# A change to a kernel

A Trainium2 kernel in raw Bass. Each change is traced through the code before it is run; then its result is given, and at the end why.

## The inputs

From the reference program:

~~~python
D_MODEL = 1024
BATCH = 1
SEQ = 256
DEPTH = 1
MEM_LEN = 256
EPS = 1e-6
S5_WIDTH = 512
S5_GROUP = 16
S5_GROUPS = S5_WIDTH // S5_GROUP
S5_STATE = 64
SGU_WIDTH = 1024
SGU_HEADS = 8
SGU_HEAD_DIM = SGU_WIDTH // SGU_HEADS
CHUNK = 128
XATTN_HEADS = 4
XATTN_HEAD_DIM = D_MODEL // XATTN_HEADS
D_FF = ((8 * D_MODEL // 3 + 255) // 256) * 256
OFF_U = S5_WIDTH
OFF_V = OFF_U + SGU_WIDTH
OFF_GA = OFF_V + SGU_WIDTH
OFF_GB = OFF_GA + D_MODEL
IN_COLS = OFF_GB + D_MODEL
DEPTH_2 = 2
HEAD_DIM = 64
NA_HEADS = 8
NA_WIDTH = NA_HEADS * HEAD_DIM
GRID_W = 64
NA_KH_MAX = 8
NA_KW = 16
NA_QCOLS = 16
NA_KCOLS = NA_QCOLS + NA_KW
SW_HEADS = 8
SW_KV_HEADS = 2
SW_GROUP = SW_HEADS // SW_KV_HEADS
SW_WIDTH = SW_HEADS * HEAD_DIM
SW_KV_WIDTH = SW_KV_HEADS * HEAD_DIM
SW_WINDOW = 128
SW_BLOCK = 128
ROT_DIM = HEAD_DIM // 4
ROPE_THETA = 500000.0
OFF_QNA = NA_WIDTH
OFF_KNA = 2 * NA_WIDTH
OFF_VNA = 3 * NA_WIDTH
OFF_QSW = OFF_VNA + SW_WIDTH
OFF_KSW = OFF_QSW + SW_KV_WIDTH
def setup_inputs(seed=0):
    out = dict(first_inputs(seed))
    for name, value in second_inputs(seed + 1).items():
        if name != "x":
            out[name + "_2"] = value
    return out
def setup_inputs(seed=0):
    import zlib
    import numpy as np
    out = dict(_drawn_inputs(seed))
    spreads = {}
    factors = {'mix_norm_g': 4.813,
     's5_lam_re': 64.0,
     's5_lam_im': 25.248,
     's5_log_step': 28.939,
     's5_b_re': 40.496,
     's5_b_im': 40.928,
     's5_c_re': 40.96,
     's5_c_im': 40.208,
     'sgu_ln_g': 8.0,
     'sgu_ln_b': 8.0,
     'sgu_bias': 7.67,
     'xattn_norm_g': 8.0,
     'mem_norm_g': 8.0,
     'ffn_norm_g': 4.039,
     'final_norm_g': 2.759,
     'emb_ln_g_2': 2.87,
     'emb_ln_b_2': 2.811,
     'b_gate_2': 8.0,
     'na_rpb_2': 8.0,
     'sw_sink_2': 8.0,
     'w_branch_na_2': 3.361,
     'w_branch_sw_2': 4.879,
     'w_out_2': 2.759}
    for name, (base, spread) in spreads.items():
        noise = np.random.default_rng([zlib.crc32(name.encode()), seed]).standard_normal(out[name].shape)
        drawn = base * np.exp(spread * noise) if base else spread * noise
        out[name] = __import__('jax').numpy.asarray(drawn.astype(out[name].dtype))
    for name, factor in factors.items():
        out[name] = (out[name] * factor).astype(out[name].dtype)
    return out
~~~

## The kernel

This version passes the check below. Parts that the changes do not touch are left out, as marked.

~~~python
from contextlib import ExitStack
import numpy as np
import concourse.bass as bass
from concourse import mybir
P = 128
TOK = 256
TB = TOK // P
D = 1024
KD = D // P
SLOTS = 7
CHUNK_F = 2048
BANKS = 8
BF = 512
ALU = mybir.AluOpType
ACT = mybir.ActivationFunctionType
F32 = mybir.dt.float32
I32 = mybir.dt.int32
AX_X = mybir.AxisListType.X
S5_G, S5_P, S5_C = 32, 64, 16
PAIRS = S5_G // 2
BLK = 2 * PAIRS
FF_STEPS = 2816 // 256
MOE_E = 8
MOE_PER = 3584 // 256
MOE_STEPS = MOE_E * MOE_PER
ALPHA = 4.0 ** 0.25
EPS = 1e-6
LN_EPS = 1e-5
XSCALE = 256.0 ** -0.5
HSCALE = 64.0 ** -0.5
NORMS = ("x", "mem", "zv", "xattn", "ffn", "final", "emb", "ln1_0", "ln2_0", "ln1_1", "ln2_1")
def ffn_chunks(name, steps):
    out = [("k8", name + "_gate", 0), ("k8", name + "_up", 0)]
    for s in range(1, steps):
        out += [("k8", name + "_gate", s), ("k8", name + "_up", s), ("k2", name + "_down", s - 1)]
    return out + [("k2", name + "_down", steps - 1)]
def plan_chunks():
    c = [("k8", "w_in", i) for i in range(18)]
    c += [("k8", "w_k", i) for i in range(4)] + [("k8", "w_v", i) for i in range(4)]
    c += [("k8", "w_proj_b", i) for i in range(4)]
    c += [("k4", "s5_w_glu", 0)] + [("k4", "w_proj_a", i) for i in range(2)]
    c += [("k8", w, i) for w in ("w_out", "w_q", "w_xo") for i in range(4)]
    c += ffn_chunks("ffn", FF_STEPS)
    for layer in range(2):
        c += [("k8", f"w_in_{layer}", i) for i in range(17)]
        c += [("k4", f"w_na_{layer}", i) for i in range(2)] + [("k4", f"w_sw_{layer}", i) for i in range(2)]
        c += [("k8", f"w_out_{layer}", i) for i in range(4)]
        c += ffn_chunks("dense", FF_STEPS) if layer == 0 else ffn_chunks("moe", MOE_STEPS)
    return c
def plan_units():
    u = []
    def add(name, n):
        u.extend((name, i) for i in range(n))
    add("t_x", 4)
    add("t_mem", 4)
    add("xa", 2)
    add("zv", 4)
    add("t_b", 4)
    add("bu", BLK)
    add("zu", 4)
    add("ga", 4)
    add("gb", 4)
    add("k", 4)
    add("v", 4)
    add("sgu", 4)
    add("pb", 4)
    add("y", 4)
    add("glu", 2)
    add("pa", 4)
    add("out", 4)
    add("t_xattn", 4)
    add("q", 4)
    attention_units(u, "x", 4)
    add("xo", 4)
    add("t_ffn", 4)
    for m in range(2):
        add(f"t_in{m}", 4)
        add(f"projb{m}", 5)
        add(f"qk{m}", 4)
        add(f"ga{m}", 4)
        add(f"t_sw{m}", 3)
        add(f"gb{m}", 4)
        attention_units(u, f"na{m}", 8)
        attention_units(u, f"sw{m}", 8)
        add(f"bna{m}", 4)
        add(f"bsw{m}", 4)
        add(f"out{m}", 4)
        add(f"t_mid{m}", 4)
    add("router", 1)
    add("cb", 4)
    return u
def attention_units(u, name, heads):
    for i in range(heads + 2):
        if i < heads:
            u.append((name + "_s", i))
        if 0 <= i - 1 < heads:
            u.append((name + "_t", i - 1))
        if 0 <= i - 2 < heads:
            u.append((name + "_o", i - 2))
CHUNKS = plan_chunks()
CHUNK_AT = {c: n for n, c in enumerate(CHUNKS)}
UNITS = plan_units()
UNIT_AT = {u: n for n, u in enumerate(UNITS)}
assert len(CHUNKS) % SLOTS == 0 and len(CHUNK_AT) == len(CHUNKS) and len(UNIT_AT) == len(UNITS)
def build(nc, a, out, stop=None):
    with ExitStack() as ctx:
        def sb(name, shape, dt=F32):
            return ctx.enter_context(nc.sbuf_tensor(name, shape, dt))
        def sem(name):
            return ctx.enter_context(nc.semaphore(name))
        ring = sb("ring", [P, SLOTS, CHUNK_F])
        big = sb("big", [P, 16384])
# ... lines 113 to 117 left out
        r_ga = sb("r_ga", [P, 2048])
        r_gb = sb("r_gb", [P, 2048])
        r_k = sb("r_k", [P, 2048])
        r_v = sb("r_v", [P, 2048])
        uT = sb("uT", [P, 4, TOK])
        sguT = sb("sguT", [P, 8, P])
        ident = sb("ident", [P, P])
# ... lines 125 to 139 left out
        rsum = sb("rsum", [P, 2, TB])
        esink = sb("esink", [P, 2, TB])
        rt = sb("rt", [P, 12, TB, 8])
        ones = sb("ones", [P, P])
        psum = ctx.enter_context(nc.psum_tensor("psum", [P, BANKS, BF], F32))
        def view(region, lo, size, pat, **kw):
            return region[:, lo:lo + size].rearrange(pat, **kw)
# ... lines 147 to 163 left out
        v_t = view(r_v, 0, 2048, "p (b d) -> p b d", b=TB)
        ygT = memT[:, 0:4, :]
        yaT = memT[:, 4:8, :]
        sbias = sb("sbias", [1, 8 * P])
        prob = view(r_zv, 0, 1024, "p (n b m) -> p n b m", n=2, b=TB)
        probT = view(r_zv, 1024, 1024, "p (n b l) -> p n b l", n=2, b=TB)
        logit = uT[:, :, :].rearrange("p a t -> p (a t)").rearrange("p (n b m) -> p n b m", n=2, b=TB)
        qT = zuT
        oT = xT
        silu = view(r_zu, 0, 1024, "p (n m) -> p n m", n=2)
        hT = view(r_zu, 1024, 1024, "p (n j t) -> p n j t", n=2, j=2)
        comb = view(r_ga, 0, 2048, "p (e t) -> p e t", e=MOE_E)
        cdiag = view(r_v, 0, 2048, "p (n m) -> p n m", m=P)
        nabias = [view(big, 4096 * m, 4096, "p (h b m) -> p h b m", h=8, b=TB) for m in range(2)]
        bc = view(big, 8192, 7168, "p (n d) -> p n d", d=D)
        swmask = big[:, 15360:15872].rearrange("p (b m) -> p b m", b=TB)
        rope = big[:, 15872:15904].rearrange("p (b c f) -> p b c f", b=TB, c=2)
        wr = big[:, 15904:15968].rearrange("p (k e) -> p k e", e=8)
        qk_t = view(r_gb, 0, 1536, "p (b d) -> p b d", b=TB)
        rtmp = view(r_zv, 0, 2048, "p (n b m) -> p n b m", n=8, b=TB)
        qnT = view(r_zu, 0, 1024, "p (k t) -> p k t", t=TOK)
        knT = view(r_zu, 1024, 1024, "p (k t) -> p k t", t=TOK)
# ... lines 186 to 191 left out
        slot_full = [sem(f"slot_full{i}") for i in range(SLOTS)]
        chunk_used = sem("chunk_used")
        bank_full = [sem(f"bank_full{i}") for i in range(BANKS)]
        bank_free = [sem(f"bank_free{i}") for i in range(BANKS)]
        loads = {n: sem("ld_" + n) for n in (
            "x", "mem", "ident", "gains", "prm", "b", "lnv", "sgu", "sbias", "s5d", "cw", "bgate", "sink",
            "nab", "bc0", "bcn", "consts")}
# ... lines 199 to 216 left out
        g_full = sem("gate_full")
        u_full = sem("up_full")
        silu_ready = sem("silu_ready")
        hT_ready = sem("hT_ready")
        moe_scaled = sem("moe_scaled")
        down_done = sem("down_done")
        acc_free = sem("acc_free")
        qk_roped = sem("qk_roped")
        rexp_in = sem("rexp_in")
        rexp_out = sem("rexp_out")
        diag_ready = sem("diag_ready")
        ones_ready = sem("ones_ready")
        out_ready = sem("out_ready")
        stored = sem("stored")
        def bank(u):
            return psum[:, UNIT_AT[u] % BANKS, :]
        def open_unit(pe, u):
            n = UNIT_AT[u]
            if n >= BANKS:
                pe.wait_ge(bank_free[n % BANKS], n // BANKS)
        def close_unit(last, u):
            last.then_inc(bank_full[UNIT_AT[u] % BANKS], 1)
        def take_unit(eng, u):
            n = UNIT_AT[u]
            eng.wait_ge(bank_full[n % BANKS], n // BANKS + 1)
        def free_unit(last, u):
            last.then_inc(bank_free[UNIT_AT[u] % BANKS], 1)
        def evacuated(eng, u):
            n = UNIT_AT[u]
            eng.wait_ge(bank_free[n % BANKS], n // BANKS + 1)
        def halves(ap):
            return ap.rearrange("p (b c) -> p b c", b=2)
# ... lines 249 to 256 left out
        def sink_col(m, i):
            head = i // 2 + 4 * (i % 2)
            return sink[:, m, head:head + 1]
        block = ctx.enter_context(nc.Block())
        @block.sync
        def _(sp):
            for j in range(SLOTS):
                sp.dma_start(ring[:, j, :], a["stream"][j, :, :]).then_inc(slot_full[j], 16)
            with sp.Fori(1, len(CHUNKS) // SLOTS) as r:
                for j in range(SLOTS):
                    sp.wait_ge(chunk_used, r * SLOTS - SLOTS + j + 1)
                    sp.dma_start(ring[:, j, :], a["stream"][bass.ds(r * SLOTS + j, 1), :, :]
                                 .rearrange("a p f -> (a p) f")).then_inc(slot_full[j], 16)
        @block.gpsimd
        def _(pool):
            for q in range(4):
                take_unit(pool, ("y", q))
            for m in range(2):
                pool.dma_start(nabias[m], a["na_bias"][m]).then_inc(loads["nab"], 16)
            for n in range(7):
                pool.dma_start(bc[:, n, :], a["bc"][n:n + 1, :].to_broadcast([P, D])).then_inc(loads["bc0"], 16)
            pool.dma_start(swmask, a["sw_mask"]).then_inc(loads["consts"], 16)
            pool.dma_start(rope, a["rope"]).then_inc(loads["consts"], 16)
            pool.dma_start(wr, a["router"]).then_inc(loads["consts"], 16)
            for n in range(4):
                pool.wait_ge(xn_ready, 5 + n // 2)
                pool.dma_start(bc[:, 3 + n, :], a["bc"][7 + n:8 + n, :].to_broadcast([P, D])
                               ).then_inc(loads["bcn"], 16)
        @block.tensor
        def _(pe):
            def weights(c):
                n = CHUNK_AT[c]
                pe.wait_ge(slot_full[n % SLOTS], 16 * (n // SLOTS + 1))
                k = {"k8": KD, "k4": 4, "k2": 2}[c[0]]
                return ring[:, n % SLOTS, :].rearrange("p (k c) -> p k c", k=k)
            def release(first, chunk):
                if CHUNK_AT[chunk] > 0:
                    first.then_inc(chunk_used, 1)
# ... lines 295 to 372 left out
            def gate_up(name, s):
                for o, part, full in ((0, "_gate", g_full), (1, "_up", u_full)):
                    product_gu(2 * (s % 2) + o, weights(("k8", name + part, s)), full)
            def product_gu(b, w, full):
                for j in range(2):
                    for k in range(KD):
                        last = nc.tensor.matmul(psum[:, b, j * TOK:(j + 1) * TOK], w[:, k, j * P:(j + 1) * P],
                                                xT[:, k, :], start=(k == 0), stop=(k == KD - 1))
                        if j == k == 0:
                            last.then_inc(chunk_used, 1)
                last.then_inc(full, 1)
            def down(s, w, first, final):
                for k in range(2):
                    for b in range(TB):
                        for c in range(2):
                            last = nc.tensor.matmul(psum[:, 4 + 2 * b + c, :], hT[:, s % 2, k, b * P:(b + 1) * P],
                                                    w[:, k, c * 512:(c + 1) * 512],
                                                    start=(first and k == 0), stop=(final and k == 1),
                                                    skip_group_check=True)
                            if k == b == c == 0:
                                last.then_inc(chunk_used, 1)
                last.then_inc(down_done, 1)
            def all_banks_free(next_unit):
                n = next_unit
                for b in range(BANKS):
                    used = (n - b + BANKS - 1) // BANKS
                    if used > 0:
                        pe.wait_ge(bank_free[b], used)
            def ffn(name, steps, next_unit):
                f0 = ff0[name]
                all_banks_free(next_unit)
                for s in range(steps + 1):
                    if s < steps:
                        if s >= 2:
                            pe.wait_ge(hT_ready, f0 + s - 1)
                        gate_up(name, s)
                    if s >= 1:
                        pe.wait_ge(hT_ready, f0 + s)
                        down(s - 1, weights(("k2", name + "_down", s - 1)), s == 1, s == steps)
# ... lines 412 to 548 left out
                evacuated(pe, (f"t_mid{m}", 3))
                if m == 0:
                    ffn("dense", FF_STEPS, UNIT_AT[("t_in1", 0)])
            pe.wait_ge(loads["consts"], 48)
            open_unit(pe, ("router", 0))
            for b in range(TB):
                for k in range(KD):
                    last = nc.tensor.matmul(bank(("router", 0))[:, b * 8:(b + 1) * 8], xT[:, k, b * P:(b + 1) * P],
                                            wr[:, k, :], start=(k == 0), stop=(k == KD - 1))
            close_unit(last, ("router", 0))
            pe.wait_ge(diag_ready, 1)
            for u in range(4):
                open_unit(pe, ("cb", u))
                for n in range(4):
                    last = nc.tensor.matmul(bank(("cb", u))[:, n * P:(n + 1) * P], ones[:, :],
                                            cdiag[:, 4 * u + n, :], start=True, stop=True)
                close_unit(last, ("cb", u))
            all_banks_free(len(UNITS))
            f0 = ff0["moe"]
            c0 = CHUNK_AT[("k8", "moe_gate", 0)]
            assert c0 % SLOTS == 0
            gate_up("moe", 0)
            def moe_step(par, n, rnd, hr, first):
                if not first:
                    pe.wait_ge(hT_ready, hr - 1)
                for o, full in ((0, g_full), (1, u_full)):
                    pe.wait_ge(slot_full[(n + o) % SLOTS], rnd(n + o))
                    product_gu(2 * par + o, ring[:, (n + o) % SLOTS, :].rearrange("p (k c) -> p k c", k=KD), full)
                pe.wait_ge(hT_ready, hr)
                pe.wait_ge(slot_full[(n + 2) % SLOTS], rnd(n + 2))
                down(1 - par, ring[:, (n + 2) % SLOTS, :].rearrange("p (k c) -> p k c", k=2), first, False)
            r0 = c0 // SLOTS
            moe_step(1, 2, lambda n: 16 * (r0 + n // SLOTS + 1), f0 + 1, True)
            turns = (MOE_STEPS - 2) // 14
            with pe.Fori(0, turns) as t:
                for i in range(14):
                    moe_step(i % 2, 5 + 3 * i, lambda n: t * (16 * 6) + 16 * (r0 + n // SLOTS + 1),
                             t * 14 + (f0 + 2 + i), False)
            for s in range(2 + 14 * turns, MOE_STEPS):
                moe_step(s % 2, 3 * s - 1, lambda n: 16 * (r0 + n // SLOTS + 1), f0 + s, False)
            pe.wait_ge(hT_ready, f0 + MOE_STEPS)
            down(MOE_STEPS - 1, weights(("k2", "moe_down", MOE_STEPS - 1)), False, True)
        @block.scalar
        def _(act):
            def load(dst, src, name):
                act.dma_start(dst, src).then_inc(loads[name], 16)
# ... lines 595 to 599 left out
            load(b_raw, a["s5_b"], "b")
            load(ln_v, a["sgu_ln"].rearrange("(o a) d -> o a d", o=1).to_broadcast([P, 2, D]), "lnv")
            load(sguT[:, :, :], a["sgu_w"], "sgu")
            load(sbias[:, :], a["sgu_bias"], "sbias")
            load(s5d[:, :], a["s5_d"], "s5d")
            load(bgate[:, :, :], a["b_gate"], "bgate")
            load(sink[:, :, :], a["sink"].rearrange("(o a) d -> o a d", o=1).to_broadcast([P, 2, 8]), "sink")
            stds = [0]
            def std():
                stds[0] += 1
                act.wait_ge(var_ready, stds[0])
                nc.scalar.activation(sd[:, :], ve[:, :], ACT.Sqrt).then_inc(std_ready, 1)
# ... lines 612 to 623 left out
            def out_of(u, dst, func):
                take_unit(act, u)
                free_unit(nc.scalar.activation(dst, halves(bank(u)), func), u)
# ... lines 627 to 692 left out
                out_of(("k", i), kT[:, 2 * i:2 * i + 2, :], ACT.Copy)
            for i in range(4):
                out_of(("v", i), v_t[:, :, i * 256:(i + 1) * 256], ACT.Copy)
            for q in range(4):
                evacuated(act, ("y", q))
                nc.scalar.activation(ygT[:, q, :], ygT[:, q, :], ACT.Gelu_apprx_tanh).then_inc(yg_ready, 1)
            for i in range(2):
# ... lines 700 to 753 left out
                    std()
            act.wait_ge(rexp_in, 1)
            nc.scalar.activation(rt[:, 8, :, 0], rt[:, 7, :, 0], ACT.Exp).then_inc(rexp_out, 1)
            for u in range(4):
                out_of(("cb", u), comb[:, 2 * u:2 * u + 2, :], ACT.Copy)
            f0 = ff0["moe"]
            for s in range(2):
                act.wait_ge(g_full, f0 + s + 1)
                nc.scalar.activation(silu[:, s, :], psum[:, 2 * s, :], ACT.Silu).then_inc(silu_ready, 1)
            with act.Fori(1, MOE_STEPS // 2) as t:
                for s in range(2):
                    act.wait_ge(g_full, t * 2 + (f0 + s + 1))
                    act.wait_ge(hT_ready, t * 2 + (f0 + s - 1))
                    nc.scalar.activation(silu[:, s, :], psum[:, 2 * s, :], ACT.Silu).then_inc(silu_ready, 1)
            std()
            act.wait_ge(out_ready, 1)
            act.dma_start(out.rearrange("a (b p) d -> p (a b) d", p=P), h[:, :, :]).then_inc(stored, 16)
            act.wait_ge(stored, 16)
        @block.vector
        def _(dve):
            V = nc.vector
            steps = [0]
            def link(ins):
                steps[0] += 1
                ins.then_inc(dve_step, 1)
                dve.wait_ge(dve_step, steps[0])
# ... lines 780 to 797 left out
            def scaled(dst, src, ready):
                for b in range(TB):
                    last = V.tensor_scalar(dst[:, b, :], src[:, b, :], rstd[:, b:b + 1], None, ALU.mult)
                last.then_inc(ready, 1)
            def layer_norm(x, g, b_, eps):
                stats(x, False, eps)
                for b in range(TB):
                    last = V.tensor_scalar(x[:, b, :], x[:, b, :], mv[:, b, 0:1], rstd[:, b:b + 1],
                                           ALU.subtract, ALU.mult)
                link(last)
                for b in range(TB):
                    last = V.tensor_tensor(x[:, b, :], x[:, b, :], g, ALU.mult)
                link(last)
                for b in range(TB):
                    last = V.tensor_tensor(x[:, b, :], x[:, b, :], b_, ALU.add)
                return last
# ... lines 814 to 862 left out
                    V.tensor_tensor(hT[:, s % 2, :, :], halves(silu[:, s % 2, :]), halves(psum[:, 2 * (s % 2) + 1, :]),
                                    ALU.mult).then_inc(hT_ready, 1)
            def add_sums(n, alpha=None):
                dve.wait_ge(down_done, (FF_STEPS, 2 * FF_STEPS, 2 * FF_STEPS + MOE_STEPS)[n - 1])
                for b in range(TB):
                    for c in range(2):
                        hs = h[:, b, c * 512:(c + 1) * 512]
                        acc = psum[:, 4 + 2 * b + c, :]
                        if alpha is None:
                            last = V.tensor_tensor(hs, hs, acc, ALU.add)
                        else:
                            last = V.scalar_tensor_tensor(hs, hs, alpha, acc, ALU.mult, ALU.add)
                last.then_inc(acc_free, 1)
                dve.wait_ge(acc_free, n)
# ... lines 877 to 884 left out
            LR, LI, LS, STEP, X, KF, R, H, KI, ER = range(10)
            ANG, KA, MAG, NR, ARE, AIM, CRE, CIM, T1, T2 = 12, 10, 11, 13, 14, 15, 16, 17, 18, 19
            SN, SH = 20, 21
# ... lines 888 to 970 left out
                    def at(o):
                        return states[:, bass.ds(t * per + (j + o), 1), :, :].rearrange("p a r k -> p (a r) k")
# ... lines 973 to 1034 left out
            layer_norm(h, bc[:, 1, :], bc[:, 2, :], LN_EPS).then_inc(xn_ready, 1)
            dve.wait_ge(xn_ready, 4)
            dve.wait_ge(loads["nab"], 32)
            dve.wait_ge(loads["consts"], 48)
            dve.wait_ge(loads["sink"], 16)
            for m in range(2):
                evacuated(dve, (f"projb{m}", 4))
# ... lines 1042 to 1103 left out
            link(V.tensor_scalar(den, ex, 1.0, None, ALU.add))
            link(V.reciprocal(w1, den))
            link(V.tensor_tensor(w2, ex, w1, ALU.mult))
            V.tensor_tensor(f1, f1, w1.to_broadcast([P, TB, 8]), ALU.mult)
            link(V.tensor_tensor(f2, f2, w2.to_broadcast([P, TB, 8]), ALU.mult))
            link(V.tensor_tensor(f1, f1, f2, ALU.add))
            for e in range(MOE_E):
                for b in range(TB):
                    last = V.tensor_scalar(cdiag[:, 2 * e + b, :], ident[:, :], f1[:, b, e:e + 1], None, ALU.mult)
            last.then_inc(diag_ready, 1)
            f0 = ff0["moe"]
            evacuated(dve, ("cb", 3))
            def moe_mul(s, n, e_comb, first):
                dve.wait_ge(silu_ready, n + 1)
                sl = halves(silu[:, s % 2, :])
                V.tensor_tensor(sl, sl, e_comb, ALU.mult).then_inc(moe_scaled, 1)
                dve.wait_ge(u_full, n + 1)
                if not first:
                    dve.wait_ge(down_done, n - 1)
                dve.wait_ge(moe_scaled, n - f0 + 1)
                V.tensor_tensor(hT[:, s % 2, :, :], sl, halves(psum[:, 2 * (s % 2) + 1, :]),
                                ALU.mult).then_inc(hT_ready, 1)
            with dve.Fori(0, MOE_E) as e:
                for s in range(MOE_PER):
                    cb = comb[:, bass.ds(e, 1), :].to_broadcast([P, 2, TOK])
                    moe_mul(s, e * MOE_PER + (f0 + s), cb, False)
            add_sums(3, ALPHA)
            last = layer_norm(h, bc[:, 5, :], bc[:, 6, :], LN_EPS)
            last.then_inc(out_ready, 1)
def weight_stream(w):
    out = np.empty((len(CHUNKS), P, CHUNK_F), np.float32)
    for n, (kind, name, i) in enumerate(CHUNKS):
        m = w[name]
        if m.ndim == 3:
            per = MOE_PER
            m, i = m[i // per], i % per
        if kind == "k2":
            out[n] = m[256 * i:256 * i + 256].reshape(2, P, D).transpose(1, 0, 2).reshape(P, CHUNK_F)
        else:
            k, cols = (KD, 256) if kind == "k8" else (4, 512)
            part = m[:, cols * i:cols * (i + 1)]
            out[n] = part.reshape(k, P, cols).transpose(1, 0, 2).reshape(P, CHUNK_F)
    return out
def pair_heads():
    return np.concatenate([np.arange(64) + 64 * hd for i in range(4) for hd in (i, i + 4)])
def na_bias_layout(rpb):
    q, k = np.arange(TOK)[:, None], np.arange(TOK)[None, :]
    qr, qc, kr, kc = q // 64, q % 64, k // 64, k % 64
    start = np.clip(qc - 8, 0, 48)
    valid = (kc >= start) & (kc < start + 16)
    dr, dc = kr - qr + 7, np.clip(kc - qc + 15, 0, 30)
    out = np.where(valid[None], rpb[:, dr, dc], np.float32(-1e30))
    return out.reshape(8, TB, P, TOK).transpose(2, 0, 1, 3)
def layout(i):
# ... lines 1158 to 1173 left out
    def col(v):
        return v.reshape(-1, P).T
    def states(v):
        v = v.reshape(2, PAIRS, 2, S5_P, *v.shape[3:])
        return np.moveaxis(v, (2, 3), (0, 1)).reshape(P, BLK, *v.shape[4:])
# ... lines 1179 to 1184 left out
    pos = np.arange(TOK, dtype=np.float32)
# ... lines 1186 to 1190 left out
    return {
# ... lines 1192 to 1203 left out
        "sink": f["sw_sink_2"],
        "na_bias": np.stack([na_bias_layout(f["na_rpb_2"][m]) for m in range(2)]),
        "sw_mask": band, "rope": rope,
        "router": f["moe_router_2"][0].reshape(KD, P, 8).transpose(1, 0, 2),
        "bc": np.stack([f["final_norm_g"], f["emb_ln_g_2"], f["emb_ln_b_2"]]
                       + [f[n][m] for m in range(2) for n in ("ln1_g_2", "ln1_b_2", "ln2_g_2", "ln2_b_2")]),
    }
def kernel(**inputs):
# ... lines 1212 to 1215 left out
    for name, v in layout(inputs).items():
        arrays["in_" + name] = np.ascontiguousarray(v)
        aps[name] = nc.dram_tensor("in_" + name, v.shape, mybir.dt.from_np(v.dtype), kind="ExternalInput").ap()
    out = nc.dram_tensor("out_dram", (1, TOK, D), F32, kind="ExternalOutput").ap()
# ... lines 1220 to 1223 left out
~~~

## The check

Each version is built for the chip and then run in the instruction-level simulator with its race detector on. The run must end, and the outputs must be finite and agree with the reference within bounds. A version can fail by a data race, a semaphore race, a deadlock, NaN or inf, wrong values, a read of memory that it has not written, or a refusal by the build. The simulator fills memory that was never written with NaN and refuses most reads of bytes that still belong to an earlier tile.

## Change 1, to the kernel above

~~~diff
--- before.py
+++ after.py
@@ -22,7 +22,10 @@
 FF_STEPS = 2816 // 256
 MOE_E = 8
 MOE_PER = 3584 // 256
-MOE_STEPS = MOE_E * MOE_PER
+MOE_CHUNKS = 3 * MOE_PER
+CAP = P
+OVER = (2 * TOK) // (CAP + 1)
+PASSES = MOE_E + OVER + 1
 ALPHA = 4.0 ** 0.25
 EPS = 1e-6
 LN_EPS = 1e-5
@@ -34,6 +37,14 @@
     for s in range(1, steps):
         out += [("k8", name + "_gate", s), ("k8", name + "_up", s), ("k2", name + "_down", s - 1)]
     return out + [("k2", name + "_down", steps - 1)]
+def moe_chunks(e):
+    out = []
+    for s in range(MOE_PER + 2):
+        if s < MOE_PER:
+            out += [("k8", "moe_gate", e * MOE_PER + s), ("k8", "moe_up", e * MOE_PER + s)]
+        if s >= 2:
+            out.append(("k2", "moe_down", e * MOE_PER + s - 2))
+    return out
 def plan_chunks():
     c = [("k8", "w_in", i) for i in range(18)]
     c += [("k8", "w_k", i) for i in range(4)] + [("k8", "w_v", i) for i in range(4)]
@@ -45,7 +56,10 @@
         c += [("k8", f"w_in_{layer}", i) for i in range(17)]
         c += [("k4", f"w_na_{layer}", i) for i in range(2)] + [("k4", f"w_sw_{layer}", i) for i in range(2)]
         c += [("k8", f"w_out_{layer}", i) for i in range(4)]
-        c += ffn_chunks("dense", FF_STEPS) if layer == 0 else ffn_chunks("moe", MOE_STEPS)
+        if layer == 0:
+            c += ffn_chunks("dense", FF_STEPS)
+    for e in range(MOE_E):
+        c += moe_chunks(e)
     return c
 def plan_units():
     u = []
@@ -87,7 +101,7 @@
         add(f"out{m}", 4)
         add(f"t_mid{m}", 4)
     add("router", 1)
-    add("cb", 4)
+    add("pos", 1)
     return u
 def attention_units(u, name, heads):
     for i in range(heads + 2):
@@ -101,7 +115,8 @@
 CHUNK_AT = {c: n for n, c in enumerate(CHUNKS)}
 UNITS = plan_units()
 UNIT_AT = {u: n for n, u in enumerate(UNITS)}
-assert len(CHUNKS) % SLOTS == 0 and len(CHUNK_AT) == len(CHUNKS) and len(UNIT_AT) == len(UNITS)
+MOE_C0 = CHUNK_AT[("k8", "moe_gate", 0)]
+assert len(CHUNKS) % SLOTS == 0 and MOE_C0 % SLOTS == 0 and MOE_CHUNKS % SLOTS == 0 and len(CHUNK_AT) == len(CHUNKS) and len(UNIT_AT) == len(UNITS)
 def build(nc, a, out, stop=None):
     with ExitStack() as ctx:
         def sb(name, shape, dt=F32):
@@ -140,6 +155,7 @@
         rsum = sb("rsum", [P, 2, TB])
         esink = sb("esink", [P, 2, TB])
         rt = sb("rt", [P, 12, TB, 8])
+        mask = rt[:, 11, :, :]
         ones = sb("ones", [P, P])
         psum = ctx.enter_context(nc.psum_tensor("psum", [P, BANKS, BF], F32))
         def view(region, lo, size, pat, **kw):
@@ -164,7 +180,7 @@
         v_t = view(r_v, 0, 2048, "p (b d) -> p b d", b=TB)
         ygT = memT[:, 0:4, :]
         yaT = memT[:, 4:8, :]
-        sbias = sb("sbias", [1, 8 * P])
+        sbias = yaT.rearrange("p a t -> p (a t)")
         prob = view(r_zv, 0, 1024, "p (n b m) -> p n b m", n=2, b=TB)
         probT = view(r_zv, 1024, 1024, "p (n b l) -> p n b l", n=2, b=TB)
         logit = uT[:, :, :].rearrange("p a t -> p (a t)").rearrange("p (n b m) -> p n b m", n=2, b=TB)
@@ -172,13 +188,25 @@
         oT = xT
         silu = view(r_zu, 0, 1024, "p (n m) -> p n m", n=2)
         hT = view(r_zu, 1024, 1024, "p (n j t) -> p n j t", n=2, j=2)
-        comb = view(r_ga, 0, 2048, "p (e t) -> p e t", e=MOE_E)
-        cdiag = view(r_v, 0, 2048, "p (n m) -> p n m", m=P)
+        xe = view(r_ga, 0, 1024, "p (k m) -> p k m", k=KD)
+        o_e = view(r_ga, 1024, 1024, "p (c d) -> p c d", c=2)
+        pick = view(r_gb, 0, 256, "p (b m) -> p b m", b=TB)
+        pickT = view(r_gb, 256, 256, "p (b m) -> p b m", b=TB)
+        e_silu = view(r_gb, 512, 512, "p (n m) -> p n m", n=2)
+        e_h = view(r_gb, 1024, 512, "p (n m) -> p n m", n=2)
+        e_hT = view(r_gb, 1536, 512, "p (n k m) -> p n k m", n=2, k=2)
+        ysum = view(r_v, 0, 2048, "p (b d) -> p b d", b=TB)
+        pass_pos = sb("pass_pos", [P, TB, PASSES])
+        pass_w = sb("pass_w", [P, TB, PASSES])
+        over = sb("over", [P, 4, PASSES - MOE_E, 8])
+        table = sb("table", [P, 8], I32)
         nabias = [view(big, 4096 * m, 4096, "p (h b m) -> p h b m", h=8, b=TB) for m in range(2)]
         bc = view(big, 8192, 7168, "p (n d) -> p n d", d=D)
         swmask = big[:, 15360:15872].rearrange("p (b m) -> p b m", b=TB)
         rope = big[:, 15872:15904].rearrange("p (b c f) -> p b c f", b=TB, c=2)
         wr = big[:, 15904:15968].rearrange("p (k e) -> p k e", e=8)
+        before = big[:, 15968:16096]
+        iota = big[:, 16096:16224]
         qk_t = view(r_gb, 0, 1536, "p (b d) -> p b d", b=TB)
         rtmp = view(r_zv, 0, 2048, "p (n b m) -> p n b m", n=8, b=TB)
         qnT = view(r_zu, 0, 1024, "p (k t) -> p k t", t=TOK)
@@ -218,13 +246,26 @@
         u_full = sem("up_full")
         silu_ready = sem("silu_ready")
         hT_ready = sem("hT_ready")
-        moe_scaled = sem("moe_scaled")
         down_done = sem("down_done")
         acc_free = sem("acc_free")
         qk_roped = sem("qk_roped")
         rexp_in = sem("rexp_in")
         rexp_out = sem("rexp_out")
-        diag_ready = sem("diag_ready")
+        mask_ready = sem("mask_ready")
+        table_ready = sem("table_ready")
+        pick_ready = sem("pick_ready")
+        gathered = sem("gathered")
+        xe_act = sem("xe_act")
+        xe_dve = sem("xe_dve")
+        hT_full = sem("hT_full")
+        hT_moved = sem("hT_moved")
+        oe_full = sem("oe_full")
+        oe_act = sem("oe_act")
+        oe_dve = sem("oe_dve")
+        pickT_full = sem("pickT_full")
+        pickT_ready = sem("pickT_ready")
+        scattered = sem("scattered")
+        y_added = sem("y_added")
         ones_ready = sem("ones_ready")
         out_ready = sem("out_ready")
         stored = sem("stored")
@@ -267,6 +308,16 @@
                     sp.wait_ge(chunk_used, r * SLOTS - SLOTS + j + 1)
                     sp.dma_start(ring[:, j, :], a["stream"][bass.ds(r * SLOTS + j, 1), :, :]
                                  .rearrange("a p f -> (a p) f")).then_inc(slot_full[j], 16)
+            sp.wait_ge(table_ready, 1)
+            n_over = sp.value_load(table[0:1, 1:2], min_val=0, max_val=OVER)
+            with sp.If(n_over > 0):
+                with sp.Fori(0, n_over) as p:
+                    e = sp.value_load(table[0:1, bass.ds(p + 2, 1)], min_val=0, max_val=MOE_E - 1)
+                    with sp.Fori(0, MOE_CHUNKS // SLOTS) as r:
+                        for j in range(SLOTS):
+                            sp.wait_ge(chunk_used, p * MOE_CHUNKS + r * SLOTS + (len(CHUNKS) - SLOTS + j + 1))
+                            sp.dma_start(ring[:, j, :], a["stream"][bass.ds(e * MOE_CHUNKS + r * SLOTS + (MOE_C0 + j), 1), :, :]
+                                         .rearrange("a p f -> (a p) f")).then_inc(slot_full[j], 16)
         @block.gpsimd
         def _(pool):
             for q in range(4):
@@ -278,6 +329,8 @@
             pool.dma_start(swmask, a["sw_mask"]).then_inc(loads["consts"], 16)
             pool.dma_start(rope, a["rope"]).then_inc(loads["consts"], 16)
             pool.dma_start(wr, a["router"]).then_inc(loads["consts"], 16)
+            pool.dma_start(before, a["before"]).then_inc(loads["consts"], 16)
+            pool.dma_start(iota, a["iota"]).then_inc(loads["consts"], 16)
             for n in range(4):
                 pool.wait_ge(xn_ready, 5 + n // 2)
                 pool.dma_start(bc[:, 3 + n, :], a["bc"][7 + n:8 + n, :].to_broadcast([P, D])
@@ -549,45 +602,103 @@
                 evacuated(pe, (f"t_mid{m}", 3))
                 if m == 0:
                     ffn("dense", FF_STEPS, UNIT_AT[("t_in1", 0)])
-            pe.wait_ge(loads["consts"], 48)
+            pe.wait_ge(loads["consts"], 80)
             open_unit(pe, ("router", 0))
             for b in range(TB):
                 for k in range(KD):
                     last = nc.tensor.matmul(bank(("router", 0))[:, b * 8:(b + 1) * 8], xT[:, k, b * P:(b + 1) * P],
                                             wr[:, k, :], start=(k == 0), stop=(k == KD - 1))
             close_unit(last, ("router", 0))
-            pe.wait_ge(diag_ready, 1)
-            for u in range(4):
-                open_unit(pe, ("cb", u))
-                for n in range(4):
-                    last = nc.tensor.matmul(bank(("cb", u))[:, n * P:(n + 1) * P], ones[:, :],
-                                            cdiag[:, 4 * u + n, :], start=True, stop=True)
-                close_unit(last, ("cb", u))
+            pe.wait_ge(mask_ready, 1)
+            open_unit(pe, ("pos", 0))
+            pos = bank(("pos", 0))
+            nc.tensor.matmul(pos[:, 0:8], before, mask[:, 0, :], start=True, stop=True)
+            nc.tensor.matmul(pos[:, 8:16], ones[:, :], mask[:, 0, :], start=True, stop=False)
+            nc.tensor.matmul(pos[:, 8:16], before, mask[:, 1, :], start=False, stop=True)
+            nc.tensor.matmul(pos[:, 16:24], ones[:, :], mask[:, 0, :], start=True, stop=False)
+            close_unit(nc.tensor.matmul(pos[:, 16:24], ones[:, :], mask[:, 1, :], start=False, stop=True),
+                       ("pos", 0))
             all_banks_free(len(UNITS))
+            def gather():
+                for k in range(KD):
+                    for b in range(TB):
+                        last = nc.tensor.matmul(psum[:, 6 + k // 4, (k % 4) * P:(k % 4 + 1) * P],
+                                                h[:, b, k * P:(k + 1) * P], pick[:, b, :],
+                                                start=(b == 0), stop=(b == TB - 1))
+                last.then_inc(gathered, 1)
+            def transpose_pick():
+                for b in range(TB):
+                    last = nc.tensor.transpose(psum[:, 3, b * P:(b + 1) * P], pick[:, b, :], ident[:, :])
+                last.then_inc(pickT_full, 1)
+            pe.wait_ge(pick_ready, 1)
+            gather()
+            transpose_pick()
             f0 = ff0["moe"]
-            c0 = CHUNK_AT[("k8", "moe_gate", 0)]
-            assert c0 % SLOTS == 0
-            gate_up("moe", 0)
-            def moe_step(par, n, rnd, hr, first):
-                if not first:
-                    pe.wait_ge(hT_ready, hr - 1)
-                for o, full in ((0, g_full), (1, u_full)):
-                    pe.wait_ge(slot_full[(n + o) % SLOTS], rnd(n + o))
-                    product_gu(2 * par + o, ring[:, (n + o) % SLOTS, :].rearrange("p (k c) -> p k c", k=KD), full)
-                pe.wait_ge(hT_ready, hr)
-                pe.wait_ge(slot_full[(n + 2) % SLOTS], rnd(n + 2))
-                down(1 - par, ring[:, (n + 2) % SLOTS, :].rearrange("p (k c) -> p k c", k=2), first, False)
-            r0 = c0 // SLOTS
-            moe_step(1, 2, lambda n: 16 * (r0 + n // SLOTS + 1), f0 + 1, True)
-            turns = (MOE_STEPS - 2) // 14
-            with pe.Fori(0, turns) as t:
-                for i in range(14):
-                    moe_step(i % 2, 5 + 3 * i, lambda n: t * (16 * 6) + 16 * (r0 + n // SLOTS + 1),
-                             t * 14 + (f0 + 2 + i), False)
-            for s in range(2 + 14 * turns, MOE_STEPS):
-                moe_step(s % 2, 3 * s - 1, lambda n: 16 * (r0 + n // SLOTS + 1), f0 + s, False)
-            pe.wait_ge(hT_ready, f0 + MOE_STEPS)
-            down(MOE_STEPS - 1, weights(("k2", "moe_down", MOE_STEPS - 1)), False, True)
+            pe.wait_ge(table_ready, 1)
+            n_pass = pe.value_load(table[0:1, 0:1], min_val=MOE_E, max_val=MOE_E + OVER)
+            with pe.Fori(0, n_pass) as p:
+                chunk = [0]
+                def next_chunk(k):
+                    n = chunk[0]
+                    chunk[0] += 1
+                    pe.wait_ge(slot_full[n % SLOTS], p * (16 * MOE_CHUNKS // SLOTS)
+                               + 16 * (MOE_C0 // SLOTS + n // SLOTS + 1))
+                    return ring[:, n % SLOTS, :].rearrange("p (k c) -> p k c", k=k)
+                def half_product(s, o):
+                    w = next_chunk(KD)
+                    for k in range(KD):
+                        last = nc.tensor.matmul(psum[:, s % 2, o * 256:(o + 1) * 256], xe[:, k, :], w[:, k, :],
+                                                start=(k == 0), stop=(k == KD - 1))
+                        if k == 0:
+                            last.then_inc(chunk_used, 1)
+                    if o == 1:
+                        last.then_inc(u_full, 1)
+                def transpose_h(s):
+                    pe.wait_ge(hT_ready, p * MOE_PER + (f0 + s + 1))
+                    for k in range(2):
+                        last = nc.tensor.transpose(psum[:, 2, (2 * (s % 2) + k) * P:(2 * (s % 2) + k + 1) * P],
+                                                   e_h[:, s % 2, k * P:(k + 1) * P], ident[:, :])
+                    last.then_inc(hT_full, 1)
+                def expert_down(s):
+                    pe.wait_ge(hT_moved, p * MOE_PER + (s + 1))
+                    w = next_chunk(2)
+                    for k in range(2):
+                        for c in range(2):
+                            last = nc.tensor.matmul(psum[:, 4 + c, :], e_hT[:, s % 2, k, :],
+                                                    w[:, k, c * 512:(c + 1) * 512],
+                                                    start=(s == 0 and k == 0), stop=(s == MOE_PER - 1 and k == 1),
+                                                    skip_group_check=True)
+                            if k == c == 0:
+                                last.then_inc(chunk_used, 1)
+                    if s == MOE_PER - 1:
+                        last.then_inc(oe_full, 1)
+                pe.wait_ge(xe_act, p + 1)
+                pe.wait_ge(xe_dve, p + 1)
+                for s in range(MOE_PER):
+                    if s < 2:
+                        pe.wait_ge(y_added, p * 4 + (s + 1))
+                    pe.wait_ge(hT_ready, p * MOE_PER + (f0 + s - 1))
+                    half_product(s, 0)
+                    half_product(s, 1)
+                    if s == 2:
+                        pe.wait_ge(y_added, p * 4 + 4)
+                    if s >= 2:
+                        expert_down(s - 2)
+                    if s >= 1:
+                        transpose_h(s - 1)
+                expert_down(MOE_PER - 2)
+                transpose_h(MOE_PER - 1)
+                pe.wait_ge(pick_ready, p + 2)
+                gather()
+                expert_down(MOE_PER - 1)
+                transpose_pick()
+                pe.wait_ge(oe_act, p + 1)
+                pe.wait_ge(oe_dve, p + 1)
+                pe.wait_ge(pickT_ready, p + 1)
+                for b in range(TB):
+                    for c in range(2):
+                        nc.tensor.matmul(psum[:, 4 * b + c, :], pickT[:, b, :], o_e[:, c, :],
+                                         start=True, stop=True).then_inc(scattered, 1)
         @block.scalar
         def _(act):
             def load(dst, src, name):
@@ -600,7 +711,6 @@
             load(b_raw, a["s5_b"], "b")
             load(ln_v, a["sgu_ln"].rearrange("(o a) d -> o a d", o=1).to_broadcast([P, 2, D]), "lnv")
             load(sguT[:, :, :], a["sgu_w"], "sgu")
-            load(sbias[:, :], a["sgu_bias"], "sbias")
             load(s5d[:, :], a["s5_d"], "s5d")
             load(bgate[:, :, :], a["b_gate"], "bgate")
             load(sink[:, :, :], a["sink"].rearrange("(o a) d -> o a d", o=1).to_broadcast([P, 2, 8]), "sink")
@@ -693,6 +803,7 @@
                 out_of(("k", i), kT[:, 2 * i:2 * i + 2, :], ACT.Copy)
             for i in range(4):
                 out_of(("v", i), v_t[:, :, i * 256:(i + 1) * 256], ACT.Copy)
+            act.dma_start(sbias[0:1, :], a["sgu_bias"]).then_inc(loads["sbias"], 16)
             for q in range(4):
                 evacuated(act, ("y", q))
                 nc.scalar.activation(ygT[:, q, :], ygT[:, q, :], ACT.Gelu_apprx_tanh).then_inc(yg_ready, 1)
@@ -754,20 +865,37 @@
                     std()
             act.wait_ge(rexp_in, 1)
             nc.scalar.activation(rt[:, 8, :, 0], rt[:, 7, :, 0], ACT.Exp).then_inc(rexp_out, 1)
-            for u in range(4):
-                out_of(("cb", u), comb[:, 2 * u:2 * u + 2, :], ACT.Copy)
             f0 = ff0["moe"]
-            for s in range(2):
-                act.wait_ge(g_full, f0 + s + 1)
-                nc.scalar.activation(silu[:, s, :], psum[:, 2 * s, :], ACT.Silu).then_inc(silu_ready, 1)
-            with act.Fori(1, MOE_STEPS // 2) as t:
-                for s in range(2):
-                    act.wait_ge(g_full, t * 2 + (f0 + s + 1))
-                    act.wait_ge(hT_ready, t * 2 + (f0 + s - 1))
-                    nc.scalar.activation(silu[:, s, :], psum[:, 2 * s, :], ACT.Silu).then_inc(silu_ready, 1)
+            def move_xe(n):
+                act.wait_ge(gathered, n)
+                nc.scalar.activation(xe[:, 0:4, :], psum[:, 6, :].rearrange("p (k m) -> p k m", k=4),
+                                     ACT.Copy).then_inc(xe_act, 1)
+            def move_pickT(n):
+                act.wait_ge(pickT_full, n)
+                nc.scalar.activation(pickT, halves(psum[:, 3, 0:TOK]), ACT.Copy).then_inc(pickT_ready, 1)
+            move_xe(1)
+            move_pickT(1)
+            act.wait_ge(table_ready, 1)
+            n_pass = act.value_load(table[0:1, 0:1], min_val=MOE_E, max_val=MOE_E + OVER)
+            with act.Fori(0, n_pass) as p:
+                for s in range(MOE_PER + 1):
+                    if s < MOE_PER:
+                        act.wait_ge(u_full, p * MOE_PER + (f0 + s + 1))
+                        nc.scalar.activation(e_silu[:, s % 2, :], psum[:, s % 2, 0:256], ACT.Silu
+                                             ).then_inc(silu_ready, 1)
+                    if s >= 1:
+                        act.wait_ge(hT_full, p * MOE_PER + s)
+                        nc.scalar.activation(e_hT[:, (s - 1) % 2, :, :],
+                                             halves(psum[:, 2, 256 * ((s - 1) % 2):256 * ((s - 1) % 2) + 256]),
+                                             ACT.Copy).then_inc(hT_moved, 1)
+                move_xe(p + 2)
+                act.wait_ge(oe_full, p + 1)
+                nc.scalar.activation(o_e[:, 0, :], psum[:, 4, :], ACT.Copy).then_inc(oe_act, 1)
+                act.wait_ge(scattered, p * 4 + 4)
+                move_pickT(p + 2)
             std()
             act.wait_ge(out_ready, 1)
-            act.dma_start(out.rearrange("a (b p) d -> p (a b) d", p=P), h[:, :, :]).then_inc(stored, 16)
+            act.dma_start(out.rearrange("a (b p) d -> p (a b) d", p=P), ysum).then_inc(stored, 16)
             act.wait_ge(stored, 16)
         @block.vector
         def _(dve):
@@ -863,7 +991,7 @@
                     V.tensor_tensor(hT[:, s % 2, :, :], halves(silu[:, s % 2, :]), halves(psum[:, 2 * (s % 2) + 1, :]),
                                     ALU.mult).then_inc(hT_ready, 1)
             def add_sums(n, alpha=None):
-                dve.wait_ge(down_done, (FF_STEPS, 2 * FF_STEPS, 2 * FF_STEPS + MOE_STEPS)[n - 1])
+                dve.wait_ge(down_done, FF_STEPS * n)
                 for b in range(TB):
                     for c in range(2):
                         hs = h[:, b, c * 512:(c + 1) * 512]
@@ -1035,7 +1163,7 @@
             layer_norm(h, bc[:, 1, :], bc[:, 2, :], LN_EPS).then_inc(xn_ready, 1)
             dve.wait_ge(xn_ready, 4)
             dve.wait_ge(loads["nab"], 32)
-            dve.wait_ge(loads["consts"], 48)
+            dve.wait_ge(loads["consts"], 80)
             dve.wait_ge(loads["sink"], 16)
             for m in range(2):
                 evacuated(dve, (f"projb{m}", 4))
@@ -1104,32 +1232,75 @@
             link(V.tensor_scalar(den, ex, 1.0, None, ALU.add))
             link(V.reciprocal(w1, den))
             link(V.tensor_tensor(w2, ex, w1, ALU.mult))
+            V.tensor_tensor(mask, f1, f2, ALU.add).then_inc(mask_ready, 1)
             V.tensor_tensor(f1, f1, w1.to_broadcast([P, TB, 8]), ALU.mult)
             link(V.tensor_tensor(f2, f2, w2.to_broadcast([P, TB, 8]), ALU.mult))
-            link(V.tensor_tensor(f1, f1, f2, ALU.add))
-            for e in range(MOE_E):
+            link(V.tensor_tensor(pass_w[:, :, 0:8], f1, f2, ALU.add))
+            take_unit(dve, ("pos", 0))
+            pos = bank(("pos", 0))
+            V.scalar_tensor_tensor(l2, pos[:, 0:16].rearrange("p (b e) -> p b e", e=8), 1.0, mask, ALU.add, ALU.mult)
+            last = V.tensor_copy(m2[:, 0, :], pos[:, 16:24])
+            free_unit(last, ("pos", 0))
+            evacuated(dve, ("pos", 0))
+            V.tensor_scalar(pass_pos[:, :, 0:8], l2, -1.0, None, ALU.add)
+            link(V.tensor_scalar(m2[:, 0, :], m2[:, 0, :], float(CAP), None, ALU.is_gt))
+            link(V.tensor_tensor_scan(m2[:, 1, :], ones[:, 0:8], m2[:, 0, :], 0.0, ALU.mult, ALU.add))
+            n_x = PASSES - MOE_E
+            sel, prod = over[:, 0, :, :], over[:, 1, :, :]
+            for j in range(n_x):
+                last = V.scalar_tensor_tensor(sel[:, j, :], m2[:, 1, :], float(j + 1), m2[:, 0, :],
+                                              ALU.is_equal, ALU.mult)
+            link(last)
+            link(V.tensor_scalar(c1_, l2, -float(CAP), None, ALU.add))
+            red = over[:, 3, 0, 0:n_x]
+            for b in range(TB):
+                link(V.tensor_tensor(prod, sel, c1_[:, b, :].unsqueeze(1).to_broadcast([P, n_x, 8]), ALU.mult))
+                link(V.tensor_reduce(red, prod, AX_X, ALU.add))
+                link(V.tensor_scalar(pass_pos[:, b, MOE_E:], red, -1.0, None, ALU.add))
+                link(V.tensor_tensor(prod, sel, pass_w[:, b, 0:8].unsqueeze(1).to_broadcast([P, n_x, 8]), ALU.mult))
+                link(V.tensor_reduce(pass_w[:, b, MOE_E:], prod, AX_X, ALU.add))
+            link(V.tensor_tensor(prod, sel, iota[:, 0:8].unsqueeze(1).to_broadcast([P, n_x, 8]), ALU.mult))
+            link(V.tensor_reduce(red, prod, AX_X, ALU.add))
+            V.tensor_copy(table[:, 2:2 + n_x], red)
+            V.tensor_scalar(table[:, 0:1], m2[:, 1, 7:8], float(MOE_E), None, ALU.add)
+            V.tensor_copy(table[:, 1:2], m2[:, 1, 7:8]).then_inc(table_ready, 1)
+            def build_pick(n, col):
                 for b in range(TB):
-                    last = V.tensor_scalar(cdiag[:, 2 * e + b, :], ident[:, :], f1[:, b, e:e + 1], None, ALU.mult)
-            last.then_inc(diag_ready, 1)
+                    last = V.tensor_scalar(pick[:, b, :], iota, col(b), None, ALU.is_equal)
+                last.then_inc(pick_ready, 1)
+            def move_xe(n):
+                dve.wait_ge(gathered, n)
+                V.tensor_copy(xe[:, 4:8, :], psum[:, 7, :].rearrange("p (k m) -> p k m", k=4)).then_inc(xe_dve, 1)
+            build_pick(0, lambda b: pass_pos[:, b, 0:1])
+            for b in range(TB):
+                for c in range(2):
+                    V.tensor_scalar(ysum[:, b, c * 512:(c + 1) * 512], h[:, b, c * 512:(c + 1) * 512], ALPHA, None,
+                                    ALU.mult).then_inc(y_added, 1)
+            move_xe(1)
             f0 = ff0["moe"]
-            evacuated(dve, ("cb", 3))
-            def moe_mul(s, n, e_comb, first):
-                dve.wait_ge(silu_ready, n + 1)
-                sl = halves(silu[:, s % 2, :])
-                V.tensor_tensor(sl, sl, e_comb, ALU.mult).then_inc(moe_scaled, 1)
-                dve.wait_ge(u_full, n + 1)
-                if not first:
-                    dve.wait_ge(down_done, n - 1)
-                dve.wait_ge(moe_scaled, n - f0 + 1)
-                V.tensor_tensor(hT[:, s % 2, :, :], sl, halves(psum[:, 2 * (s % 2) + 1, :]),
-                                ALU.mult).then_inc(hT_ready, 1)
-            with dve.Fori(0, MOE_E) as e:
+            dve.wait_ge(table_ready, 1)
+            n_pass = dve.value_load(table[0:1, 0:1], min_val=MOE_E, max_val=MOE_E + OVER)
+            with dve.Fori(0, n_pass) as p:
                 for s in range(MOE_PER):
-                    cb = comb[:, bass.ds(e, 1), :].to_broadcast([P, 2, TOK])
-                    moe_mul(s, e * MOE_PER + (f0 + s), cb, False)
-            add_sums(3, ALPHA)
-            last = layer_norm(h, bc[:, 5, :], bc[:, 6, :], LN_EPS)
-            last.then_inc(out_ready, 1)
+                    dve.wait_ge(silu_ready, p * MOE_PER + (f0 + s + 1))
+                    V.tensor_tensor(e_h[:, s % 2, :], e_silu[:, s % 2, :], psum[:, s % 2, 256:512],
+                                    ALU.mult).then_inc(hT_ready, 1)
+                    if s == 2:
+                        dve.wait_ge(gathered, p + 1)
+                        dve.wait_ge(pickT_full, p + 1)
+                        build_pick(p, lambda b: pass_pos[:, b, bass.ds(p + 1, 1)])
+                move_xe(p + 2)
+                dve.wait_ge(oe_full, p + 1)
+                V.tensor_copy(o_e[:, 1, :], psum[:, 5, :]).then_inc(oe_dve, 1)
+                for b in range(TB):
+                    for c in range(2):
+                        dve.wait_ge(scattered, p * 4 + (2 * b + c + 1))
+                        ys = ysum[:, b, c * 512:(c + 1) * 512]
+                        V.scalar_tensor_tensor(ys, psum[:, 4 * b + c, :], pass_w[:, b, bass.ds(p, 1)], ys,
+                                               ALU.mult, ALU.add).then_inc(y_added, 1)
+            dve.wait_ge(loads["bcn"], 16 * 4)
+            dve.wait_ge(y_added, n_pass * 4 + 4)
+            layer_norm(ysum, bc[:, 5, :], bc[:, 6, :], LN_EPS).then_inc(out_ready, 1)
 def weight_stream(w):
     out = np.empty((len(CHUNKS), P, CHUNK_F), np.float32)
     for n, (kind, name, i) in enumerate(CHUNKS):
@@ -1204,6 +1375,8 @@
         "sink": f["sw_sink_2"],
         "na_bias": np.stack([na_bias_layout(f["na_rpb_2"][m]) for m in range(2)]),
         "sw_mask": band, "rope": rope,
+        "before": np.triu(np.ones((P, P), np.float32), 1),
+        "iota": np.broadcast_to(np.arange(P, dtype=np.float32), (P, P)),
         "router": f["moe_router_2"][0].reshape(KD, P, 8).transpose(1, 0, 2),
         "bc": np.stack([f["final_norm_g"], f["emb_ln_g_2"], f["emb_ln_b_2"]]
                        + [f[n][m] for m in range(2) for n in ("ln1_g_2", "ln1_b_2", "ln2_g_2", "ln2_b_2")]),
~~~

### Trace

1. The hunks in order.
- Constants: `MOE_CHUNKS=42`, `CAP=128`, `OVER=512//129=3`, `PASSES=12`.
- `moe_chunks(e)` sets a new order. Unit `cb` becomes `pos`.
- `mask` aliases `rt` row 11. `sbias` aliases `yaT`. The views `xe`, `o_e`, `pick`, `pickT`, `e_silu`, `e_h`, `e_hT` and `ysum` are new, as are `pass_pos`, `pass_w`, `over` and `table`.
- `before` and `iota` go into `big`, and new semaphores appear.
- sync: overflow reloads. gpsimd: two more DMAs.
- PE: position matmuls, then a dynamic pass loop. ACT and DVE: matching loops. `sbias` is loaded later. `ysum` is the output. The host supplies `before` and `iota`.

2. Space. `sbias` gives back 4096 bytes per partition. The additions are 96 + 96 + 512 + 32 = 736 bytes. Usage shrinks. `before` ends at column 16096 and `iota` at 16224, below 16384.

3. Chunk order. Steps 0 and 1 give gate and up. Steps 2..13 give gate, up, down(s-2). Then come down 12 and down 13. That is 28+14=42 = 6 rings of 7. The PE calls `half_product` twice, then `expert_down(s-2)` from s=2, then 12 and 13 after the loop, so the orders agree. Chunks total 18+8+4+3+12+33+50+33+336=497=71·7, and `MOE_C0`=161=23·7. Pass p waits `p*96 + 16*(23+n//7+1)`. Pass 8, slot 0 asks 768+384=1152=16·72, the 72nd load of slot 0, which is the first overflow reload.

4. Can the reload overwrite a slot in use, or block? Chunk 0 gives no increment, so `chunk_used`=n once the first matmul of chunk n ends. Reload j=0 waits 497-7+0+1=491: chunk 491 has begun, so 490 is finished. Reload j=6 waits 497, given by the first matmul of pass 8, which needs only slot 0. The PE completes matmuls in program order by the Trainium skill's tensor engine page. No cycle arises.

5. Routing arithmetic. `before[k,m]=1` for m>k, so `pos[:,0:8]` counts earlier tokens in block 0; 8:16 adds block 0's total; 16:24 is the grand total on every partition. Three groups share one bank, but each completes before the next `start=True`, so clearing the written bits hurts no open sum. `l2=(pos+1)*mask`; minus 1 gives the slot or -1. An expert has at most 256 tokens, so one extra pass of 128 suffices, and at most 3 experts exceed 128.

6. Overflow columns. The scan gives the inclusive count of overflowing experts; `sel[j]` picks the one with count j+1. `red=l2-128`, minus 1, is slot-128 for late tokens; non-members give -129, early members at most -1. Column 11 stays -1. `iota` yields the expert index. Prefetch reads `pass_pos` at p+1; the largest p is 10, so 11, inside 12. `table` is used up to column 5 of 8.

7. DVE hazards here. `pass_w`, `sel`, `red` and `prod` are each followed by `link` before dependents. `l2` is unlinked, but the following copy carries `bank_free` and `evacuated` waits for it; DVE is strict FIFO. `mask` is followed by two linked operations before DVE reads it. `f1` is overwritten in place after `mask` reads it, with no `link` between the two. The three `table` writes end in `table_ready`, and all four readers wait for 1.

8. Does row 11 of `rt` hold a live value, such as `w2`, when `mask` is written? The lines naming `w1`, `w2`, `den`, `c1_` and `m2` are left out. Printed lines show only rows 7 and 8. This stays open. If `w2` lived there, weights would be wrong.

9. `sbias` over `yaT`. The ACT DMA is issued after `take_unit(("v",3))`, so the PE has finished reading `memT` for k and v. Unit `sgu` follows v, and `glu`, which precedes writes of `yaT`, follows `sgu`. The PE wait on `loads["sbias"]` and the operand slice are left out; a wait placed before v would hang, but nothing printed shows one.

10. Gather. `lhsT=h` block [tokens, 128 dims], `rhs=pick` [tokens, 128 slots]: output [dims, slots], eight of them fill banks 6 and 7. `xe[:,k,:]` as stationary gives [slots, 256]. Scatter takes `pickT` [slots, tokens] and `o_e`, giving [tokens, 512]. Shapes agree; all PSUM writes are fp32. Unused slots are zero and stay zero.

11. Banks 0 and 1. Pass 0 waits `y_added` 1 and 2, met by the initial four increments. Pass p waits 4p+1, which is the read of bank 0 in pass p-1, and 4p+2 for bank 1. Inside a pass, step s waits `hT_ready` f0+14p+s-1, which means step s-2 was multiplied, its silu before that. ACT waits `u_full` after both halves; DVE waits `silu_ready`, so no two engines share the bank. Scatter comes after `transpose_h(13)` has waited on f0+14p+14.

12. Bank 2. `transpose_h(s-1)` writes one half; could ACT still read the other? `expert_down(s-2)` stands before it and waits `hT_moved` 14p+s-1, the previous move. For 13, `expert_down(12)` waits for 13 moves. At the next pass, `expert_down(13)` waited for 14. Closed.

13. Bank 3. `transpose_pick` in pass p has no direct wait on `pickT_ready` p+1. ACT's earlier move precedes its silu of pass p on a FIFO queue, and the PE has waited `hT_ready`, which follows that silu. The chain orders it. `pickT` itself is rewritten after `scattered` 4p+4.

14. Banks 4 to 7. Down starts after `y_added` 4p+4. Scatter follows `oe_act` and `oe_dve` p+1. Gather of pass p follows `xe_act` and `xe_dve` p+1. Initial use follows `all_banks_free` and `pick_ready`, itself after DVE's dense sums.

15. SBUF reuse. `e_h[s%2]` is rewritten after `silu_ready`, hence after half_product(s), which follows transpose_h(s-2). `e_hT` for step t follows `transpose_h(t)`, behind `expert_down(t-2)`. `pick` is rewritten after `gathered` and `pickT_full` p+1. `xe` is rewritten after `gathered` p+2, behind every gate and up matmul.

16. Deadlock walk for pass 0. PE s=0 needs `xe_act`, `xe_dve`, `y_added` 1. DVE's build at s=2 needs gather 1, already issued. After step 13 the PE waits `pick_ready` 2, given at s=2. ACT's step 14 moves `e_hT` before `move_xe(2)`, so `expert_down(13)` proceeds; then `oe_full`, copies, scatter, y sums. Last pass: the extra gather uses a built column. No cycle. Removed `g_full`, `moe_scaled` and `down_done` waits have no remaining MoE user.

17. End. `ysum` gets 4+4·n_pass increments; DVE waits for `n_pass*4+4`, and `bcn` 64 for gains. Between passes the PE wait at s=2 transitively orders `ysum`. `consts` is 5·16=80 at both waits. `std()` counts remain static since no `link` or `std` lies in the loops.

18. Weighing. No printed fault survives. The riskiest new access is the bank 3 rewrite, closed by the `transpose_h` wait on `hT_ready`. Residual risk lies in `rt` row 11, the unseen `sbias` use and register-indexed scalar operands. The forecast is a pass.

Verdict before the run: it passes the check (chance of passing: 75 in 100).

### Result

The version passed the check.

## Why change 1 passed

A near version failed with a data race:

~~~text
PsumBankConflict: PSUM bank conflict (core 0): Activation READ(psum) and the earlier PE WRITE(psum) both use PSUM bank 0, partitions 0-31, and nothing orders them: the earlier instruction is PE instruction #3083 and engine Activation is only synchronized with PE instructions through #3075.
Prior Instruction I-4040 :  PE Matmult out=[dt.float32@psum_set+256:[[4096, 128], [1, 256]]] in=[dt.float32@ring_set+3840:[[14336, 128], [1, 256]], dt.float32@r_ga_set+896:[[2048, 128], [1, 128]]] start_tensor_calc=False stop_tensor_calc=True tile_size=(128, 128) tile_position=(0, 0)  update:S[up_full]++1
[cut]
~~~

From that version to this one:

~~~diff
--- before.py
+++ after.py
@@ -645,5 +645,5 @@
                                + 16 * (MOE_C0 // SLOTS + n // SLOTS + 1))
                     return ring[:, n % SLOTS, :].rearrange("p (k c) -> p k c", k=k)
-                def half_product(s, o, full):
+                def half_product(s, o):
                     w = next_chunk(KD)
                     for k in range(KD):
@@ -652,5 +652,6 @@
                         if k == 0:
                             last.then_inc(chunk_used, 1)
-                    last.then_inc(full, 1)
+                    if o == 1:
+                        last.then_inc(u_full, 1)
                 def transpose_h(s):
                     pe.wait_ge(hT_ready, p * MOE_PER + (f0 + s + 1))
@@ -678,12 +679,12 @@
                         pe.wait_ge(y_added, p * 4 + (s + 1))
                     pe.wait_ge(hT_ready, p * MOE_PER + (f0 + s - 1))
-                    half_product(s, 0, g_full)
-                    half_product(s, 1, u_full)
-                    if s >= 1:
-                        transpose_h(s - 1)
+                    half_product(s, 0)
+                    half_product(s, 1)
                     if s == 2:
                         pe.wait_ge(y_added, p * 4 + 4)
                     if s >= 2:
                         expert_down(s - 2)
+                    if s >= 1:
+                        transpose_h(s - 1)
                 expert_down(MOE_PER - 2)
                 transpose_h(MOE_PER - 1)
@@ -880,5 +881,5 @@
                 for s in range(MOE_PER + 1):
                     if s < MOE_PER:
-                        act.wait_ge(g_full, p * MOE_PER + (f0 + s + 1))
+                        act.wait_ge(u_full, p * MOE_PER + (f0 + s + 1))
                         nc.scalar.activation(e_silu[:, s % 2, :], psum[:, s % 2, 0:256], ACT.Silu
                                              ).then_inc(silu_ready, 1)
@@ -1283,5 +1284,4 @@
                 for s in range(MOE_PER):
                     dve.wait_ge(silu_ready, p * MOE_PER + (f0 + s + 1))
-                    dve.wait_ge(u_full, p * MOE_PER + (f0 + s + 1))
                     V.tensor_tensor(e_h[:, s % 2, :], e_silu[:, s % 2, :], psum[:, s % 2, 256:512],
                                     ALU.mult).then_inc(hT_ready, 1)
~~~

The place most likely to break is the shared bank of a gate and up pair. `half_product` writes both halves into `psum[:, s % 2, o * 256:(o + 1) * 256]`, while ACT reads `psum[:, s % 2, 0:256]`. `if o == 1:` gives `last.then_inc(u_full, 1)` only after the up half, and ACT waits for `u_full` before its Silu. DVE reads the up half after `silu_ready`, so PE, ACT and DVE take the bank in turn.

The near version signalled `g_full` after the gate half and let ACT start on it, with the up half still being written. Its message names an Activation read against a PE write at `psum_set+256`, whose update is `up_full`: the up product in bank 0. Disjoint columns do not help. The message states the bank and partitions 0-31, and the Trainium skill's PSUM page says that two engines in one bank and quadrant collide on silicon, with wrong data and status 1004.

The near version also ran `transpose_h(s - 1)` before `expert_down(s - 2)`. ACT moves result s-2 only after silu s-1, so `hT_ready` did not cover that read of bank 2. That is likely a second conflict, not run. Here the `hT_moved` wait in `expert_down` comes first.

On a chip. No chip run of this version is shown, and a pass in the simulator leaves that open.

The trace in hindsight. The forecast was right. Step 11 decided it: "ACT waits `u_full` after both halves; DVE waits `silu_ready`". Step 12 closed the bank 2 order. Recounts agree: 497 chunks, `MOE_C0` 161, 1152=16·72, 736 added bytes, `consts` 80. Step 18 ranked bank 3 as the riskiest access, though the near run failed in bank 0, already closed in step 11. Steps 8 and 9 rested on left-out lines about `rt` row 11 and the use of `sbias`; the pass settles both for the run inputs. It does not show how many overflow passes ran, so step 4's reload stays supported by the count alone.

To carry over. When two matmul products are packed into halves of one PSUM bank, check that each reader on another engine waits for the last write to the bank, not just to its own columns, or that the write to the other half waits for that reader. When a wait sits inside a helper, check which bank rewrite it protects at each position of the call.
